# A change to a kernel

A Trainium2 kernel in Tile. Each change is traced through the code before it is run; then its result is given, and at the end why.

## The inputs

From the reference program:

~~~python
D_MODEL = 1024
BATCH = 1
SEQ = 256
DEPTH = 2
N_EVEN = (DEPTH + 1) // 2
N_ODD = DEPTH // 2
RMS_EPS = 1e-6
A_HEADS = 8
A_KV_HEADS = 2
A_HEAD_DIM = 64
A_WINDOW = 128
B_HEADS = 4
B_KEY_DIM = 64
B_VAL_DIM = 128
B_GATE_RANK = 16
B_GATE_TAU = 16.0
B_CHUNK = 64
C_HEADS = 8
C_HEAD_DIM = 128
C_BLOCK = 256
C_TOPK = 3
C_ROW_BLOCK = 128
REL_BUCKETS = 32
REL_MAX_DIST = 128
REL_HEADS = 8
MOE_GROUPS = 4
MOE_EXPERTS_PER_GROUP = 8
MOE_EXPERTS = MOE_GROUPS * MOE_EXPERTS_PER_GROUP
MOE_TOPK = 2
MOE_HIDDEN = 512
MOE_ROW_BLOCK = 128
EVEN_SPLITS = (A_HEADS * A_HEAD_DIM, A_KV_HEADS * A_HEAD_DIM, A_KV_HEADS * A_HEAD_DIM,
               B_HEADS * B_KEY_DIM, B_HEADS * B_KEY_DIM, B_HEADS * B_VAL_DIM,
               B_HEADS * B_VAL_DIM, B_GATE_RANK)
EVEN_IN = sum(EVEN_SPLITS)
EVEN_MIX = A_HEADS * A_HEAD_DIM + B_HEADS * B_VAL_DIM
ODD_MIX = C_HEADS * C_HEAD_DIM
DEPTH_2 = 1
NSA_HEADS = 8
NSA_KV_GROUPS = 2
NSA_HEAD_DIM = 64
CMP_LEN = 32
CMP_STRIDE = 16
def setup_inputs(seed=0):
    out = dict(first_inputs(seed))
    for name, value in second_inputs(seed + 1).items():
        if name != "x":
            out[name + "_2"] = value
    return out
def setup_inputs(seed=0):
    import zlib
    import numpy as np
    out = dict(_drawn_inputs(seed))
    spreads = {}
    factors = {'a_q_norm': 3.801,
     'a_k_norm': 2.677,
     'a_sinks': 3.364,
     'c_q_norm': 8.0,
     'c_k_norm': 5.949,
     'moe_b_group': 4.232,
     'moe_b_expert': 3.59,
     'attn_norm_2': 5.194,
     'cmp_pos_2': 28.352,
     'hg_norm_2': 32.728,
     'ffn_norm_2': 11.629,
     'b_grp_2': 9.439,
     'b_rtr_2': 35.191,
     'final_norm_2': 26.838}
    for name, (base, spread) in spreads.items():
        noise = np.random.default_rng([zlib.crc32(name.encode()), seed]).standard_normal(out[name].shape)
        drawn = base * np.exp(spread * noise) if base else spread * noise
        out[name] = jnp.asarray(drawn.astype(out[name].dtype))
    for name, factor in factors.items():
        out[name] = (out[name] * factor).astype(out[name].dtype)
    return out
~~~

## The kernel

This version passes the check below. Parts that the changes do not touch are left out, as marked.

~~~python
import math
from contextlib import ExitStack
import numpy as np
import concourse.bass as bass
import concourse.tile as tile
from concourse import mybir
FT = mybir.dt.float32
FR = mybir.dt.float32r
I32 = mybir.dt.int32
U32 = mybir.dt.uint32
AF = mybir.ActivationFunctionType
OP = mybir.AluOpType
AX = mybir.AxisListType
PSUM = bass.MemoryType.PSUM
DRAM = bass.MemoryType.DRAM
P = 128
D = 1024
KC = D // P
T = 256
NT = T // P
EPS = 1e-6
NEG = -1e30
E = 32
# ... lines 24 to 29 stand in the diff
    i = np.arange(P)
    c = {}
    sel = np.zeros((P, 16), f)
# ... lines 33 to 37 left out
    c["k_main"] = np.concatenate([
        np.eye(P, dtype=f),
        (i[:, None] < i[None, :]).astype(f),
        np.ones((P, P), f),
        np.arange(CAP, dtype=f)[None].repeat(P, 0),
# ... lines 43 to 66 left out
    lv.append(np.eye(P, dtype=bool))
# ... lines 68 to 97 left out
    add = np.where(cm, 0, NEG).astype(f)
    add[:, :, 15] = 2 * NEG
    c["k_cmp"] = np.concatenate([add.reshape(P, -1), cm.astype(f).reshape(P, -1)], 1)
# ... lines 101 to 110 left out
class Net:
    def __init__(self, tc, ctx, A, out):
        self.tc, self.nc, self.A, self.out = tc, tc.nc, A, out
# ... lines 114 to 117 left out
        self.ps = pool("ps", 8, space=PSUM)
# ... lines 119 to 121 left out
        self.free, self.reserve, self.wanted = RING, 0, []
# ... lines 123 to 126 left out
        self.ident = km[:, 0:128]
        self.ltri = km[:, 128:256]
        self.ones = km[:, 256:384]
        self.iota = km[:, 384:448]
# ... lines 131 to 135 left out
        self.fp = self.fb.enter_context(tc.tile_pool(name="first", bufs=1, side="right"))
        self.rb = ExitStack()
        self.rp = self.rb.enter_context(tc.tile_pool(name="rows", bufs=1, side="right"))
        self.ga = self.fp.tile([P, D], FT, name="ga")
# ... lines 140 to 142 left out
    def slot(self, dtype=FT):
        assert self.free > 0
        self.free -= 1
        self.reserve = max(0, self.reserve - 1)
        return self.ring.tile([P, SLOT], dtype, name="slot", tag="slot")
# ... lines 148 to 155 left out
    def release(self, n=1, reserve=0):
        self.free += n
        self.reserve += reserve
        while self.wanted and self.free > 0:
            self.wanted.pop(0)()
        self.pump()
# ... lines 162 to 171 left out
                t = self.ring.tile([P, SLOT], FT, name="slot", tag="slot")
# ... lines 173 to 215 left out
    def psum(self, shape=(P, 512)):
        return self.ps.tile(list(shape), FT, name="ps", tag="ps")
    def copy(self, out, in_, eng=None):
        if eng is None:
            self.flip ^= 1
            eng = "av"[self.flip]
        if eng == "a":
            self.nc.scalar.copy(out, in_)
        else:
            self.nc.vector.tensor_copy(out, in_)
# ... lines 226 to 228 left out
    def mm(self, out, lhsT, rhs, start, stop):
        self.nc.tensor.matmul(out, lhsT=lhsT, rhs=rhs, start=start, stop=stop)
# ... lines 231 to 235 left out
    def tr(self, out, in_):
        n = in_.shape[0]
        self.nc.tensor.transpose(out, in_, self.ident[:n, :n])
    def setup(self, first):
        nc, A, c = self.nc, self.A, self.cp
# ... lines 241 to 267 left out
        A, r = self.A, self.rows[l]
# ... lines 269 to 271 left out
    def plan_mod(self, l, v, h):
        src = self.A["ada_w"][l].rearrange("(p k) n -> p k n", k=KC)[:, 4 * h:4 * h + 4, v * D:(v + 1) * D]
# ... lines 274 to 277 left out
    def mods(self, l, v, hs):
# ... lines 279 to 288 left out
        def add():
# ... lines 290 to 295 left out
    def mix(self, gen, total, mods):
        at = [(i + 1) * total // (len(mods) + 1) for i in range(len(mods))]
        mods = list(mods)
# ... lines 299 to 344 left out
    def affine(self, out, p, k, eng):
        na, nb = self.coef
        a = na[:, k:k + 1]
        if eng == "a":
            if nb is None:
                self.nc.scalar.activation(out, p, AF.Copy, scale=a)
            else:
                self.nc.scalar.activation(out, p, AF.Identity, scale=a, bias=nb[:, k:k + 1])
        elif nb is None:
            self.nc.vector.tensor_scalar(out, p, a, None, op0=OP.mult)
        else:
            self.nc.vector.tensor_scalar(out, p, a, nb[:, k:k + 1], op0=OP.mult, op1=OP.add)
    def transpose_x(self, r, mid=None, warm=0):
# ... lines 358 to 363 left out
        xv = self.x.rearrange("q t (p k) -> q t k p", k=KC)
# ... lines 365 to 373 left out
    def begin_mixer(self, turned=None, mid=None):
# ... lines 375 to 378 left out
        self.hh, self.hl = (self.slot(FR).rearrange("p (k q) -> p k q", k=KC) for i in range(2))
        for k0, p in zip(range(0, KC, 2), turned):
# ... lines 381 to 383 left out
            hh, hl = self.hh[:, k0:k0 + 2], self.hl[:, k0:k0 + 2]
# ... lines 385 to 392 left out
    def prep(self, most=9):
        nc = self.nc
        while self.cq and len(self.ready) < min(most, len(self.wbufs) - 1):
# ... lines 396 to 403 left out
            src = w[:, k:k + 2]
# ... lines 405 to 435 left out
    def hact(self):
        return [(self.hh[:, k], self.hl[:, k]) for k in range(KC)]
    def slab_tm(self, n, sink):
        return self.slab(self.hact(), KC, [[(t, 0, n, lambda p, t=t: sink(t, p)) for t in range(NT)]])
    def slab_fm(self, m, sink):
        return self.slab(self.hact(), KC, [[(None, P * i, P, lambda p, i=i: sink(i, p)) for i in range(m)]])
    def out_sink(self, t, n, gate, last):
        nc = self.nc
        def sink(p):
            sl = slice(512 * n, 512 * n + 512)
            xs = self.x[:, t, sl]
            if gate:
                tmp = self.cp.tile([P, 512], FT, name="junk", bufs=2)
                nc.vector.tensor_mul(tmp, p, self.ga[:, sl])
# ... lines 450 to 455 left out
    def out_half(self, act, gate):
        return self.slab(act, 4, [[(t, 0, 512, self.out_sink(t, n, gate, False)) for t in range(NT)] for n in range(2)])
    def out_last(self, act, gate):
# ... lines 459 to 461 left out
        self.hT = self.slot().rearrange("p (k q) -> p k q", k=KC)
        for t in range(NT):
            for n in range(2):
# ... lines 465 to 475 left out
                self.out_sink(t, n, gate, True)(p)
# ... lines 477 to 481 left out
    def plan_cols(self, key, w, c0, n):
        src = w.rearrange("(p k) n -> p k n", k=KC)[:, :, c0:c0 + n]
        m = KC if n * KC <= SLOT else 4
        for i in range(KC // m):
            self.plan((key, i), lambda t, i=i: [(t, src[:, m * i:m * i + m])], [m, n])
        self.chunks[key] = [((key, k // m), k % m, k % m == m - 2) for k in range(0, KC, 2)]
    def plan_rows(self, key, w, grouped=False):
        for i in range(2):
            ws = w[:, 512 * i:512 * i + 512]
            if grouped:
                src = ws.rearrange("(g r d) n -> g d r n", g=2, d=64)
                self.plan((key, i), lambda t, src=src: [(t[64 * g:64 * g + 64], src[g]) for g in range(2)], [4, 512])
            else:
                src = ws.rearrange("(k p) n -> p k n", p=P)
                self.plan((key, i), lambda t, src=src: [(t, src)], [4, 512])
        self.chunks[key] = [((key, i), k, k == 2) for i in range(2) for k in (0, 2)]
    def bias_setup(self, g):
        nc, A = self.nc, self.A
# ... lines 500 to 504 left out
        bm = g.tile([8, 2, 384], FT, name="bm", tag="st")
# ... lines 506 to 509 left out
        for i in range(2):
            nc.vector.tensor_add(bm[:, i], bm[:, i], p)
        nc.scalar.dma_start(self.bvec.rearrange("i h u -> h i u"), bm)
# ... lines 513 to 519 stand in the diff
        self.mm(p, self.fl, raw[:, 2 * j:2 * j + 2, :], True, True)
        self.copy(out[:, 2 * j:2 * j + 2, :], p.rearrange("q (h s) -> q h s", h=2))
    def bias_tile(self, i, out, raw):
        self.bias_load(i, raw)
        yield (0.0, 23.4)
        for j in range(4):
            self.bias_flip(out, raw, j)
            yield (0.86, 0.0)
        self.flag("bias", 0.0)
    def head_norm(self, pool, qk, heads, hd, tag):
# ... lines 530 to 536 left out
        nc.vector.tensor_reduce(ssq, sq.rearrange("p (h d) -> p h d", h=heads), axis=AX.X, op=OP.add)
        self.rstd(r, ssq, hd)
        nc.vector.tensor_mul(qk, qk, r[:, :, None].to_broadcast([P, heads, hd]))
    def plan_even(self):
        A = self.A
# ... lines 542 to 548 left out
        rest = [(i // 6, i % 6, h) for i in range(2, 8) for h in range(2)]
        self.ev = []
        for n in EVEN:
            self.ev.append(rest[:n])
            rest = rest[n:]
# ... lines 554 to 565 left out
    def even_setup(self, g):
        nc, A = self.nc, self.A
# ... lines 568 to 572 left out
        nc.scalar.dma_start(gb, A["b_gate_bias"][0].rearrange("(h p) -> p h", p=P), allow_slow_non_contiguous=True)
        self.onw = g.tile([P, P], FT, name="onw")
        nc.scalar.dma_start(self.onw, A["b_out_norm"].to_broadcast([P, P]))
# ... lines 576 to 584 left out
        nc.scalar.dma_start(sk, A["a_sinks"].to_broadcast([P, 8]))
        self.gc, self.sc_ = (wab, gup, gb, scan, mk), (nw, sk)
    def gate_split(self, g):
        wab = self.gc[0]
        wh = g.tile([P, KC, 16], FR, name="wabh")
        wl = g.tile([P, KC, 16], FR, name="wabl")
# ... lines 591 to 593 left out
    def gla(self, g, q):
        nc, A = self.nc, self.A
# ... lines 596 to 614 left out
        nc.scalar.activation(e, e, AF.Exp, scale=-1.0)
# ... lines 616 to 623 left out
        nc.scalar.activation(en, b, AF.Exp, scale=-1.0)
# ... lines 625 to 658 left out
        st = g.tile([P, 3, 2, P], FT, name="st", tag="st")
# ... lines 660 to 710 left out
        self.release(4, reserve=1)
    def swa(self, g, bias, sc):
        nc, A = self.nc, self.A
# ... lines 714 to 736 left out
    def swa_tile(self, g, n):
        nc = self.nc
        yield ("sw", "bias")
        if True:
            qT, kT, sk, bias, sc, va = self.sw
            s0 = 0 if n else P
            wd = T - s0
# ... lines 744 to 787 left out
            sl = slice(P * n, P * n + P)
            yield (("out", 2),)
            self.split(self.o[0][:, :, sl], self.o[1][:, :, sl], po.rearrange("p (r q) -> p r q", r=4))
        self.flag(("oa", n), 1.5)
    def even(self, coeffs):
        nc = self.nc
        with self.tc.tile_pool(name="even", bufs=1, reuse_waits="tile") as g:
            setup = self.bias_setup(g)
            self.setup(lambda: next(setup))
            self.reserve = 10
# ... lines 798 to 805 left out
            self.weights(["e_qa", "e_ka", "e_qb", "e_vb", "e_rb", "e_oa", "e_ob"], [self.slot(FR) for i in range(4)])
# ... lines 807 to 809 left out
            nc.gpsimd.tensor_scalar(self.nw[:, 0:1], self.nw[:, 0:1], 128 ** -0.5, None, op0=OP.mult)
            bias, sc = (self.slot().rearrange("p (h s) -> p h s", h=8) for i in range(2))
            q = [self.slot() for i in range(2)]
# ... lines 813 to 824 left out
            def s_rb(t, p):
                nc.scalar.activation(self.gs[:, t], p, AF.Silu)
                gv = self.gs[:, t].rearrange("p (h d) -> p h d", h=4)
                nc.gpsimd.tensor_mul(gv, gv, self.onw[:, None, :].to_broadcast([P, 4, P]))
# ... lines 829 to 837 left out
            def stream():
                yield from self.slab_tm(512, s_qa)
                def use_att():
                    s = self.slot()
                    self.att, self.ob = s[:, :1024], s[:, 1024:]
                    self.flag("att", 0.7)
                def use_vb():
                    s = self.slot()
# ... lines 846 to 857 left out
                self.release(2)
# ... lines 859 to 862 left out
                self.release(2)
                yield from self.mix(self.out_half([(self.o[0][:, r], self.o[1][:, r]) for r in range(4)], True), 8, self.ev[5])
                self.release()
# ... lines 866 to 868 left out
                yield ("ob",)
                yield from self.out_last([(self.o[2][:, r], self.o[3][:, r]) for r in range(4)], True)
# ... lines 871 to 877 stand in the diff
        wo = A["odd_w_out"][0]
        self.od = [[(1, 2, 0)], [(1, 2, 1)], [(1, 3, 0), (1, 3, 1)], [(1, 4, 0), (1, 4, 1)], [], [(1, 5, 0), (1, 5, 1)]]
# ... lines 880 to 887 left out
    def odd(self, coeffs):
        nc, A, tc = self.nc, self.A, self.tc
        with tc.tile_pool(name="odd", bufs=1, reuse_waits="tile") as g:
            nw = self.nw
            self.weights([("o", x) for x in (2, 0, 4, 3, 1, 5)] + [("oo", 0), ("oo", 1)],
                         [self.slot(FR) for i in range(4)])
            self.begin_mixer(mid=self.prep)
            sa = [self.slot() for i in range(2)]
# ... lines 896 to 898 left out
            self.want(lambda: R.update(v=self.slot().rearrange("p (t n) -> p t n", t=NT)))
# ... lines 900 to 912 left out
            def transposed(s):
                dst, col = (kT[s - 2], 1) if s >= 2 else (qT[s], 0)
                for t in range(NT):
# ... lines 916 to 918 left out
                    for h in range(4):
                        self.tr(p[:, P * h:P * h + P], qk[:, h])
                    nc.vector.tensor_scalar(dst[:, :, P * t:P * t + P], p.rearrange("p (h q) -> p h q", h=4),
                                            nw[:, col:col + 1], None, op0=OP.mult)
                    yield (0.9, 1.0)
                self.flag(("T", s))
            def head(h):
# ... lines 926 to 935 left out
                for n in range(NT):
                    nc.vector.tensor_tensor_reduce(sc[:, rng[n]], p[:, rng[n]], self.bias1[:, h, (0 if n else P):], 1.0,
                                                   -3e38, OP.add, OP.max, accum_out=mx[:, n:n + 1])
                nc.vector.tensor_scalar(mx, mx, -1.0, None, op0=OP.mult)
# ... lines 940 to 944 left out
                for n in range(NT):
                    nc.vector.tensor_scalar(sc[:, rng[n]], sc[:, rng[n]], den[:, n:n + 1], None, op0=OP.mult)
                yield (0.0, 0.8)
                p = self.psum((P, w))
                for b in range(3):
                    self.tr(p[:, P * b:P * b + P], sc[:, P * b:P * b + P])
# ... lines 951 to 962 left out
            def stream():
# ... lines 964 to 973 left out
                self.release(2)
# ... lines 975 to 980 left out
                yield tuple(("o", h) for h in range(4, 8))
                self.release(3, reserve=1)
# ... lines 983 to 989 stand in the diff
        self.plan_cols("n_kv", w, 512, 512)
        self.plan_cols("n_kw", w, 1024, 280)
# ... lines 992 to 1002 left out
    def rope(self, g, out, raw, n, co, si, rot, scale):
        nc = self.nc
        w = raw.shape[-1]
        pr = raw.shape[0]
        for j0 in range(0, n, 2):
# ... lines 1008 to 1011 left out
            self.mm(p, rot, raw[:, j0:j1], True, True)
            cb = co[:, None, :].to_broadcast([pr, m, w])
            sb = si[:, None, :].to_broadcast([pr, m, w])
            tmp = self.cp.tile([P, 512], FT, name="junk", bufs=2)
            tv = tmp.rearrange("p (m w) -> p m w", m=2)[:pr, :m, :w]
            nc.vector.scalar_tensor_tensor(tv, pv, scale, sb, op0=OP.mult, op1=OP.mult)
            nc.vector.scalar_tensor_tensor(out[:, j0:j1], raw[:, j0:j1], scale, cb, op0=OP.mult, op1=OP.mult)
            nc.vector.tensor_add(out[:, j0:j1], out[:, j0:j1], tv)
    def second_setup(self, g):
        nc, A = self.nc, self.A
        self.S = {}
        for nm, src, shape in (
                ("k_rope", A["k_rope"], [P, 2 * T]), ("k_ropec", A["k_ropec"], [64, 60]), ("k_rot", A["k_rot"], [P, P]),
                ("k_csel", A["k_csel"], [30, P]), ("k_vmask", A["k_vmask"], [P, 512]),
                ("pos", A["cmp_pos_2"][0].rearrange("(l q) d -> l (q d)", q=2), [16, P]),
                ("k_cmp", A["k_cmp"], [P, 64]), ("k_causal", A["k_causal"], [P, T]), ("k_scan", A["k_scan"], [P, T]),
# ... lines 1028 to 1034 stand in the diff
        rp, rc, rot, csel, pos, vmk = (self.S[k] for k in ("k_rope", "k_ropec", "k_rot", "k_csel", "pos", "k_vmask"))
        co, si = rp[:, :T], rp[:, T:]
        vmk = vmk.rearrange("p (a b c) -> p a b c", a=4, b=2)
# ... lines 1038 to 1044 left out
        self.tr(p, pos)
# ... lines 1046 to 1051 left out
        for x in range(2):
            for j in range(2):
                nc.gpsimd.tensor_add(ab[:, x, j], bv[:, j],
                                     posT[:, None, None, 8 * x:8 * x + 8].to_broadcast([P, 2, 16, 8]))
# ... lines 1056 to 1083 left out
        for r in range(4):
            nc.vector.tensor_mul(vrv[:, r], vmk[:, r], rep[:, None, :].to_broadcast([P, 2, 64]))
# ... lines 1086 to 1089 left out
        for b in range(2):
            for gg in range(2):
                for par in range(2):
                    src = ks[64 * gg:64 * gg + 64, b]
                    dst = kd[64 * par:64 * par + 64, b, gg]
                    if par:
                        nc.scalar.copy(dst, src)
                    else:
                        nc.gpsimd.tensor_copy(dst, src)
# ... lines 1099 to 1104 left out
    def nsa_attn(self, g, s):
        nc, A = self.nc, self.A
        N = self.N
        cmk, cau = self.S["k_cmp"], self.S["k_causal"]
# ... lines 1109 to 1112 left out
        for n in range(NT):
            s0 = 0 if n else P
            wd = T - s0
# ... lines 1116 to 1182 left out
            sl = slice(P * n, P * n + P)
# ... lines 1184 to 1188 left out
        self.release(3, reserve=2)
    def hgrn(self, g, q8):
        nc, A = self.nc, self.A
# ... lines 1192 to 1287 left out
        st = q8[0][:, :1536].rearrange("p (c h v) -> p c h v", c=3, h=4)
# ... lines 1289 to 1327 left out
        self.release(5, reserve=2)
    def second(self, coeffs):
        nc, tc = self.nc, self.tc
        with tc.tile_pool(name="sec", bufs=1, reuse_waits="tile") as g:
# ... lines 1332 to 1394 left out
            def s_hg(t, p):
# ... lines 1396 to 1398 left out
                nc.gpsimd.tensor_mul(gv, gv, self.hn[:, None, :].to_broadcast([P, 4, P]))
# ... lines 1400 to 1418 left out
            def stream():
# ... lines 1420 to 1432 left out
                self.mg = [self.slot().rearrange("p (c t) -> p c t", c=8) for i in range(2)]
                for j in range(4):
                    yield from self.slab_fm(4, s_mg(j))
                self.release(2)
                yield from branch(self.o[:2], 0)
                self.release()
                self.prep()
                yield ("hg",)
                self.mx = [self.slot(FR).rearrange("p (c t) -> p c t", c=8) for i in range(2)]
                yield from branch(self.o[2:], 1)
                self.release(3, reserve=1)
                coeffs()
                yield (5.0, 0.0)
                m = [(self.mx[0][:, k], self.mx[1][:, k]) for k in range(8)]
# ... lines 1447 to 1453 stand in the diff
            for nm, w in (("g", w1), ("u", w3)):
                for i in range(4):
                    src = w[2 * p + i % 2].rearrange("(p k) n -> p k n", k=KC)[:, i // 2 * 4:i // 2 * 4 + 4]
                    self.plan((l, nm, p, i), lambda t, src=src: [(t, src)], [4, 512])
            for i in range(4 if p == E // 2 - 1 else 0):
                src = [w2[2 * p + j].rearrange("(p k) n -> p k n", k=4)[:, :, 256 * i:256 * i + 256] for j in range(2)]
                self.plan((l, "d", p, i), lambda t, src=src: [(t[:, 4 * j:4 * j + 4], src[j]) for j in range(2)], [8, 256])
            for i in range(4 if p < E // 2 - 1 else 0):
                src = w2[2 * p + i % 2].rearrange("(p k) n -> p k n", k=4)[:, i // 2 * 2:i // 2 * 2 + 2]
                self.plan((l, "d", p, i), lambda t, src=src: [(t, src)], [2, D])
    def router(self, l):
        nc = self.nc
# ... lines 1466 to 1475 stand in the diff
        na, nb = self.coef
        bc = lambda a: a[:, :, None].to_broadcast([P, KC, 36])
        if nb is not None:
            tmp = self.cp.tile([P, 512], FT, name="junk", bufs=2)
            w, b = tmp[:, :KC * 36].rearrange("p (k n) -> p k n", k=KC), tmp[:, KC * 36:KC * 36 + 36]
            nc.vector.tensor_mul(w, self.wr, bc(nb))
            nc.vector.tensor_reduce(b, w.rearrange("p k n -> p n k"), axis=AX.X, op=OP.add)
        nc.vector.tensor_mul(self.wr, self.wr, bc(na))
        yield
        if nb is not None:
            p = self.psum((P, 36))
            self.mm(p, self.ones, b, True, True)
            nc.vector.tensor_add(self.br, self.br, p)
        yield
    def route_turn(self, t):
        xv = self.x.rearrange("q t (p k) -> q t k p", k=KC)
        for k0 in (0, 4):
            p = self.psum().rearrange("d (k q) -> d k q", k=4)
            for k in range(4):
                self.tr(p[:, k], xv[:, t, k0 + k])
            self.copy(self.hT[:, k0:k0 + 4, P * t:P * t + P], p, "av"[k0 // 4])
    def route_logits(self, t):
        if t == 0:
            self.lp = self.psum((P, NT, 36))
        for k in range(KC):
            self.mm(self.lp[:, t], self.hT[:, k, P * t:P * t + P], self.wr[:, k], k == 0, k == KC - 1)
    def route(self, g, r, mods):
        nc = self.nc
        lg = g.tile([P, NT, 36], FT, name="lg")
        for t in range(NT):
            nc.vector.scalar_tensor_tensor(lg[:, t], self.lp[:, t], r[:, t:t + 1], self.br, op0=OP.mult, op1=OP.add)
        late = self.mods(mods[0][0], mods[0][1], (0, 1)) if mods else None
        self.warm(1 if mods else 5)
        gl = lg[:, :, 0:4]
        el = lg[:, :, 4:36]
        def first_max(v, n, tie, nm):
            m = g.tile([P, NT], FT, name="m" + nm)
            oh = g.tile([P, NT, n], FT, name="oh" + nm)
            i = g.tile([P, NT], FT, name="i" + nm)
            bc = lambda a: a[:, :, None].to_broadcast([P, NT, n])
            tb = tie[:, None, :].to_broadcast([P, NT, n])
            nc.vector.tensor_reduce(m, v, axis=AX.X, op=OP.max)
            nc.vector.tensor_tensor(oh, v, bc(m), op=OP.is_lt)
            nc.vector.scalar_tensor_tensor(oh, oh, 64.0, tb, op0=OP.mult, op1=OP.add)
            nc.vector.tensor_reduce(i, oh, axis=AX.X, op=OP.min)
            nc.vector.tensor_tensor(oh, tb, bc(i), op=OP.is_equal)
# ... lines 1522 to 1524 left out
        gb = goh[:, :, :, None].to_broadcast([P, NT, 4, 8])
        nc.vector.tensor_mul(em, el.rearrange("p t (g e) -> p t g e", g=4), gb)
        ei = g.tile([P, NT, 8], FT, name="ei")
        nc.vector.tensor_reduce(ei, em.rearrange("p t g e -> p t e g"), axis=AX.X, op=OP.add)
        m1, o1 = first_max(ei, 8, self.tie8, "1")
        nc.vector.scalar_tensor_tensor(ei, o1, -3e38, ei, op0=OP.mult, op1=OP.add)
        m2, o2 = first_max(ei, 8, self.tie8, "2")
        mk = g.tile([P, NT, E], FT, name="mk")
        v4 = lambda a: a.rearrange("p t (g e) -> p t g e", g=4)
        r4 = lambda a: a[:, :, None, :].to_broadcast([P, NT, 4, 8])
        ob = g.tile([P, NT, 8], FT, name="ob")
        nc.vector.tensor_add(ob, o1, o2)
        nc.vector.tensor_mul(v4(mk), gb, r4(ob))
        p = self.psum((P, NT, E))
        self.mm(p[:, 0], self.ltri, mk[:, 0], True, True)
        self.mm(p[:, 1], self.ones, mk[:, 0], True, False)
        self.mm(p[:, 1], self.ltri, mk[:, 1], False, True)
        self.warm(1)
        rk = g.tile([P, NT, E], FT, name="rk")
        nc.vector.scalar_tensor_tensor(rk, p, 1.0, mk, op0=OP.add, op1=OP.mult)
        nc.vector.tensor_scalar(rk, rk, -1.0, None, op0=OP.add)
        wt = g.tile([P, NT, E], FT, name="wt")
        ti = g.tile([1, 1], I32, name="ti")
        def finish():
            ge = g.tile([P, NT, 4], FT, name="ge")
            pg = g.tile([P, NT], FT, name="pgr")
            top = g.tile([P, 1], FT, name="top")
            nc.vector.tensor_reduce(top, rk.rearrange("p t e -> p (t e)"), axis=AX.X, op=OP.max)
            p = self.psum((1, P))
            self.mm(p, top, self.ident, True, True)
            nc.vector.tensor_sub(m2, m2, m1)
            nc.scalar.activation(m2, m2, AF.Exp)
            nc.vector.tensor_sub(ge, gl, gm[:, :, None].to_broadcast([P, NT, 4]))
            nc.scalar.activation(ge, ge, AF.Exp)
            tm = g.tile([1, 1], FT, name="tm")
            nc.vector.tensor_reduce(tm, p, axis=AX.X, op=OP.max)
            nc.vector.tensor_copy(ti, tm)
            nc.vector.tensor_scalar(m1, m2, 1.0, None, op0=OP.add)
            nc.vector.tensor_reduce(pg, ge, axis=AX.X, op=OP.add)
            nc.vector.tensor_mul(m1, m1, pg)
# ... lines 1565 to 1567 left out
            for i, (o, m) in enumerate(((o1, m1), (o2, m2))):
                nc.vector.tensor_mul(ow[:, i], o, m[:, :, None].to_broadcast([P, NT, 8]))
            nc.vector.tensor_add(ow[:, 0], ow[:, 0], ow[:, 1])
            nc.vector.tensor_mul(v4(wt), gb, r4(ow[:, 0]))
        return rk, wt, ti, finish, late
    def warm(self, n):
# ... lines 1574 to 1576 left out
        for i in range(n):
            self.mm(p[:, :476], self.ident, self.km, True, True)
    def overflow(self, g, l, hT, h, rk, wt, ti, w1, w3, w2, gate):
        nc, tc = self.nc, self.tc
        wd = self.dp.tile([E, P, NT], FT, name="wd", tag="wd")
        rv = nc.values_load(ti, min_val=0, max_val=T, skip_runtime_bounds_check_because="rank < T")
        with tc.If(rv >= CAP):
# ... lines 1584 to 1603 stand in the diff
                    for j in range(2):
                        c0 = P * hc + 64 * j
                        for p, w, tag in zip(pp, (w1, w3), ("hh", "ht")):
                            c = chunk(tag).rearrange("p (k n) -> p k n", k=KC)
                            nc.scalar.dma_start(c, w[bass.ds(e, 1)].rearrange("e (p k) n -> (e p) k n", k=KC)
                                                [:, :, c0:c0 + 64])
                            for k in range(KC):
                                self.mm(p[64 * j:64 * j + 64], c[:, k], hT[:, k], k == 0, k == KC - 1)
                    nc.scalar.activation(ho[:, hc], pp[0], AF.Silu)
                    nc.vector.tensor_mul(ho[:, hc], ho[:, hc], pp[1])
                for nq in range(8):
                    c = chunk(("hh", "ht")[nq % 2]).rearrange("p (k n) -> p k n", k=4)
                    nc.scalar.dma_start(c, w2[bass.ds(e, 1)].rearrange("e (k p) n -> (e p) k n", p=P)
                                        [:, :, P * nq:P * nq + P])
                    for t in range(NT):
                        p = self.psum((P, P))
                        for hc in range(4):
                            self.mm(p, ho[:, hc, P * t:P * t + P], c[:, hc], hc == 0, hc == 3)
                        tmp = g.tile([P, 512], FT, name="sg", bufs=2)
                        nc.vector.tensor_scalar(tmp[:, :P], p, wc[:, t:t + 1], None, op0=OP.mult)
                        if gate:
                            nc.vector.tensor_mul(tmp[:, :P], tmp[:, :P], self.ga[:, P * nq:P * nq + P])
                        xs = self.x[:, t, P * nq:P * nq + P]
                        nc.vector.tensor_add(xs, xs, tmp[:, :P])
    def moe(self, l, mods, start, coeffs, slots, fill=None):
        nc, tc = self.nc, self.tc
# ... lines 1630 to 1681 stand in the diff
                    if k == 3 and mid is not None:
                        mid()
                if nm == "g":
                    sg = g.tile([P, 512], FT, name="sg", bufs=2)
# ... lines 1686 to 1696 stand in the diff
                    self.tr(ps[:, P * k:P * k + P], st["hh", p][:, k])
# ... lines 1698 to 1705 stand in the diff
                    ws = [self.get(key) for key in keys]
                    for n in range(2):
                        for k in range(2):
                            for s in range(2):
                                self.mm(pn[n][64 * s:64 * s + 64], st["ht", p][:, 2 * i + k, 64 * s:64 * s + 64],
                                        ws[s][:, k, 512 * n:512 * n + 512], i + k == 0, i + k == 2)
# ... lines 1712 to 1730 stand in the diff
                    w = self.get((l, "d", p, n))
                    for k in range(4):
                        for s in range(2):
# ... lines 1734 to 1748 stand in the diff
                        self.square(t, n, T)
                    if l == 2:
                        (nc.gpsimd, nc.vector)[n % 2].tensor_mul(fo[:, :, sl], xs, fw[:, None, sl].to_broadcast([P, NT, T]))
                for n in range(4):
                    piece(n)
                    if n:
                        add(n - 1)
                add(3)
            onehot(0)
            finish()
            gather(0)
# ... lines 1760 to 1781 stand in the diff
                    if p:
                        combine(p - 1, 0)
                    else:
                        gather_w(0)
                        start()
                        if l == 2:
# ... lines 1788 to 1794 stand in the diff
                        combine(p - 1, 1)
                if fill is not None:
                    fill(p)
                (down_last if last else down)(p)
                if p == NP - 2:
# ... lines 1800 to 1803 left out
        A = self.A
# ... lines 1805 to 1812 left out
    def final(self, o):
        nc = self.nc
        r = self.x_rstd(4)
        for t in range(NT):
            for n in range(2):
                sl = slice(512 * n, 512 * n + 512)
                if n:
                    nc.vector.tensor_scalar(o[:, t, sl], o[:, t, sl], r[:, t:t + 1], None, op0=OP.mult)
                else:
                    nc.scalar.activation(o[:, t, sl], o[:, t, sl], AF.Copy, scale=r[:, t:t + 1])
                (nc.scalar, nc.sync)[n].dma_start(self.out[0, P * t:P * t + P, sl], o[:, t, sl])
def body(tc, A, out):
    with ExitStack() as ctx:
# ... lines 1826 to 1833 left out
        n.reserve = 6
# ... lines 1835 to 1864 left out
    "w_br_nsa_2", "w_br_hg_2", "w_out_2", "ffn_norm_2", "w_grp_2", "b_grp_2", "w_rtr_2", "b_rtr_2",
    "w_gate_2", "w_up_2", "w_down_2", "final_norm_2",
]
# ... lines 1868 to 1874 stand in the diff
         for k, a in arrays.items()}
    out = nc.dram_tensor("out", (1, T, D), FT, kind="ExternalOutput").ap()
# ... lines 1877 to 1880 left out
~~~

## The check

Each version is built for the chip and then run in the instruction-level simulator with its race detector on. The run must end, and the outputs must be finite and agree with the reference within bounds. A version can fail by a data race, a semaphore race, a deadlock, NaN or inf, wrong values, a read of memory that it has not written, or a refusal by the build. The simulator fills memory that was never written with NaN and refuses most reads of bytes that still belong to an earlier tile. Tile gives a tile its slot at its first write; tiles of one tag take their slots in the order in which the code first writes them, while other ready work may be reordered; a deadlock over slots is found when the kernel is built.

## Change 1, to the kernel above

~~~diff
--- before.py
+++ after.py
@@ -24,6 +24,7 @@
 CAP = 64
 RING = 18
 SLOT = 2048
+SCRATCH = 2048
 EVEN = (1, 1, 4, 1, 1, 2, 2)
 def host_constants():
     f = np.float32
@@ -513,7 +514,7 @@
         yield
     def bias_load(self, i, raw):
         v = self.bvec
-        self.nc.gpsimd.dma_start(raw, bass.AP(tensor=v.tensor, offset=v.offset + i * 8 * 384,
+        self.nc.scalar.dma_start(raw, bass.AP(tensor=v.tensor, offset=v.offset + i * 8 * 384,
                                               ap=[[1, P], [384, 8], [1, T]]))
     def bias_flip(self, out, raw, j):
         p = self.psum()
@@ -871,7 +872,7 @@
             self.weave(self.gla(g, q), self.bias_tile(0, bias, sc), self.swa(g, bias, sc),
                        self.swa_tile(g, 1), self.swa_tile(g, 0),
                        stream())
-        self.release(5, reserve=1)
+        self.release(5, reserve=2)
     def plan_odd(self):
         A = self.A
         w = A["odd_w_in"][0]
@@ -983,7 +984,7 @@
                 yield from self.out_last([(self.o[0][:, h], self.o[1][:, h]) for h in range(4, 8)], True)
             self.qkt = {}
             self.weave(*[transposed(s) for s in (2, 0, 3, 1)], *[head(h) for h in range(8)], stream())
-        self.release(6, reserve=1)
+        self.release(6, reserve=2)
     def plan_second(self):
         A = self.A
         w = A["w_in_2"][0]
@@ -1028,7 +1029,7 @@
                 ("hn", A["hg_norm_2"].to_broadcast([P, P]), [P, P]),
                 ("ll", A["hg_lb_logits_2"].rearrange("l (h p) -> (l h) p", p=P), [8, P])):
             self.S[nm] = g.tile(shape, FT, name=nm)
-            nc.gpsimd.dma_start(self.S[nm], src)
+            nc.scalar.dma_start(self.S[nm], src)
     def nsa_prep(self, g):
         nc, A = self.nc, self.A
         N = self.N
@@ -1447,7 +1448,7 @@
                 yield from self.out_half(m[:4], False)
                 yield from self.out_last(m[4:], False)
             self.weave(self.nsa_prep(g), self.nsa_attn(g, sc), self.hgrn(g, q8), stream())
-        self.release(6, reserve=1)
+        self.release(6, reserve=2)
     def plan_moe(self, l):
         _, w1, w3, w2, _ = self.moe_args(l)
         for p in range(E // 2):
@@ -1466,10 +1467,10 @@
         wg, bg, we, be = self.moe_args(l)[0]
         wr = self.cp.tile([P, KC, 36], FT, name="wr", tag="wr")
         br = self.cp.tile([P, 36], FT, name="br", tag="br")
-        nc.gpsimd.dma_start(wr[:, :, 0:4], wg.rearrange("(p k) n -> p k n", k=KC), allow_slow_non_contiguous=True)
-        nc.gpsimd.dma_start(wr[:, :, 4:36], we.rearrange("(p k) n -> p k n", k=KC), allow_slow_non_contiguous=True)
-        nc.gpsimd.dma_start(br[:, 0:4], bg.to_broadcast([P, 4]))
-        nc.gpsimd.dma_start(br[:, 4:36], be.to_broadcast([P, 32]))
+        nc.scalar.dma_start(wr[:, :, 0:4], wg.rearrange("(p k) n -> p k n", k=KC), allow_slow_non_contiguous=True)
+        nc.scalar.dma_start(wr[:, :, 4:36], we.rearrange("(p k) n -> p k n", k=KC), allow_slow_non_contiguous=True)
+        nc.scalar.dma_start(br[:, 0:4], bg.to_broadcast([P, 4]))
+        nc.scalar.dma_start(br[:, 4:36], be.to_broadcast([P, 32]))
         self.wr, self.br = wr, br
     def route_setup(self):
         nc = self.nc
@@ -1584,20 +1585,21 @@
             wv = g.tile([P, NT, E], FT, name="wv")
             nc.vector.tensor_scalar(wv, rk, float(CAP), None, op0=OP.is_ge)
             nc.vector.tensor_mul(wv, wv, wt)
-            nc.gpsimd.dma_start(wd.rearrange("e p t -> p t e"), wv, allow_slow_non_contiguous=True)
+            nc.scalar.dma_start(wd.rearrange("e p t -> p t e"), wv, allow_slow_non_contiguous=True)
             if gate:
                 self.gate_coeffs(l, 5)
             for t in range(NT):
                 for k0 in (0, 4):
                     p = self.psum().rearrange("d (k q) -> d k q", k=4)
                     for k in range(4):
-                        self.tr(p[:, k], h[:, t, k0 + k])
+                        for i, part in enumerate(h):
+                            self.mm(p[:, k], part[:, t, k0 + k].bitcast(FT), self.ident, i == 0, i == 1)
                     for k in range(4):
                         self.affine(hT[:, k0 + k, P * t:P * t + P], p[:, k], k0 + k, "v")
             with tc.For_i(0, E, 1) as e:
                 wc = g.tile([P, NT], FT, name="wc")
                 nc.scalar.dma_start(wc, wd[bass.ds(e, 1)].rearrange("e p t -> (e p) t"))
-                ho = g.tile([P, 4, T], FT, name="y")
+                ho = g.tile([P, KC, T], FT, name="xg")[:, 0:4]
                 chunk = lambda tag: g.tile([P, 512], FT, name=tag)
                 for hc in range(4):
                     pp = [self.psum((P, T)), self.psum((P, T))]
@@ -1630,52 +1632,58 @@
         _, w1, w3, w2, gate = self.moe_args(l)
         with tc.tile_pool(name="moe", bufs=1, reuse_waits="tile") as g:
             hT = self.hT
-            h = self.slot().rearrange("p (t k q) -> p t k q", t=NT, k=KC)
+            hh, hl = (self.slot(FR).rearrange("p (t k q) -> p t k q", t=NT, k=KC) for i in range(2))
             r = self.x_rstd()
             self.route_turn(1)
             self.route_logits(1)
             xv = self.x.rearrange("q t (p k) -> q t k p", k=KC)
-            nc.scalar.activation(h[:, 0], xv[:, 0], AF.Copy, scale=r[:, 0:1])
-            nc.gpsimd.tensor_scalar(h[:, 1], xv[:, 1], r[:, 1:2], None, op0=OP.mult)
+            for t in range(NT):
+                nc.scalar.activation(hh[:, t], xv[:, t], AF.Copy, scale=r[:, t:t + 1])
+                nc.gpsimd.scalar_tensor_tensor(hl[:, t], xv[:, t], r[:, t:t + 1], hh[:, t].bitcast(FT),
+                                               op0=OP.mult, op1=OP.subtract)
             rk, wt, ti, finish, late = self.route(g, r, mods)
             NP = E // 2
             st = {}
             if l == 2:
                 fw = self.rows[1]
-            bc = lambda a, p: a[:, :, 2 * p:2 * p + 2, None].to_broadcast([P, NT, 2, CAP])
-            def onehot(p):
-                u = g.tile([P, NT, 2, CAP], FT, name="u", bufs=2)
-                nc.vector.tensor_tensor(u, self.iota[:, None, None, :].to_broadcast([P, NT, 2, CAP]), bc(rk, p),
+            bc = lambda a, e, n: a[:, :, e:e + n, None].to_broadcast([P, NT, n, CAP])
+            def onehot(j):
+                u = g.tile([P, NT, 4, CAP], FR, name="u", bufs=2)
+                nc.vector.tensor_tensor(u, self.iota[:, None, None, :].to_broadcast([P, NT, 4, CAP]), bc(rk, 4 * j, 4),
                                         op=OP.is_equal)
-                st["u", p] = u
+                st["u", j] = u
             def weighted(p):
-                uw = g.tile([P, NT, 2, CAP], FT, name="uw", bufs=2)
-                nc.vector.tensor_mul(uw, st["u", p], bc(wt, p))
+                uw = g.tile([P, NT, 2, CAP], FT, name="uw")
+                u = st["u", p // 2][:, :, p % 2 * 2:p % 2 * 2 + 2].bitcast(FT)
+                nc.vector.tensor_mul(uw, u, bc(wt, 2 * p, 2))
                 st["uw", p] = uw
-            def gather(p):
-                xg = g.tile([P, KC, P], FT, name="xg")
-                m = 4 if p else 2
-                for k0 in range(0, KC, m):
-                    ps = self.psum((P, P * m))
-                    for k in range(m):
+            def gather(j):
+                xg = g.tile([P, KC, 2 * P], FT, name="xg")
+                u = st["u", j].rearrange("p t a s -> p t (a s)")
+                for k0 in range(0, KC, 2):
+                    ps = self.psum().rearrange("p (k s) -> p k s", k=2)
+                    for k in range(2):
                         for t in range(NT):
-                            self.mm(ps[:, P * k:P * k + P], h[:, t, k0 + k], st["u", p][:, t], t == 0, t == NT - 1)
-                    for k in range(m):
-                        self.affine(xg[:, k0 + k], ps[:, P * k:P * k + P], k0 + k, "av"[k0 // m % 2])
-                st["xg", p] = xg
+                            for i, part in enumerate((hh, hl)):
+                                self.mm(ps[:, k], part[:, t, k0 + k], u[:, t], t + i == 0, t + i == 2)
+                    for k in range(2):
+                        self.affine(xg[:, k0 + k], ps[:, k], k0 + k, "av"[k])
+                st["xg"] = xg
             def gather_w(p):
                 ps = self.psum((P, T))
                 for t in range(NT):
                     self.tr(ps[:, P * t:P * t + P], st["uw", p][:, t].rearrange("p a s -> p (a s)"))
-                pg = g.tile([P, T], FT, name="pg", bufs=2)
-                self.copy(pg, ps, "a")
-                st["pg", p] = pg
+                pg = g.tile([P, T], FR, name="pg", bufs=2)
+                nc.vector.tensor_scalar(pg, ps, 0.0, None, op0=OP.is_gt)
+                ws = g.tile([P, 1], FT, name="ws", bufs=2)
+                nc.vector.tensor_reduce(ws, ps, axis=AX.X, op=OP.add)
+                st["pg", p], st["ws", p] = pg, ws
             def up(p, nm, mid=None):
                 ps = self.psum()
                 for k in range(KC):
                     keys = [(l, nm, p, k // 4 * 2 + s) for s in range(2)]
                     for s in range(2):
-                        self.mm(ps[64 * s:64 * s + 64], st["xg", p][:, k, 64 * s:64 * s + 64],
+                        self.mm(ps[64 * s:64 * s + 64], st["xg"][:, k, p % 2 * P + 64 * s:p % 2 * P + 64 * s + 64],
                                 self.get(keys[s])[:, k % 4], k == 0, k == KC - 1)
                     if k % 4 == 3:
                         self.done(*keys)
@@ -1686,11 +1694,11 @@
                     nc.scalar.activation(sg, ps, AF.Silu)
                     st["sg", p] = sg
                 else:
-                    hh = g.tile([P, 512], FT, name="hh").rearrange("p (k s) -> p k s", k=4)
-                    nc.vector.tensor_mul(hh.rearrange("s k p -> s p k"),
-                                         st["sg", p].rearrange("s (p k) -> s p k", k=4),
-                                         ps.rearrange("s (p k) -> s p k", k=4))
-                    st["hh", p] = hh
+                    ha = g.tile([P, 512], FT, name="hh").rearrange("p (k s) -> p k s", k=4)
+                    nc.vector.scalar_tensor_tensor(ha.rearrange("s k p -> s p k"),
+                                                   st["sg", p].rearrange("s (p k) -> s p k", k=4), st["ws", p],
+                                                   ps.rearrange("s (p k) -> s p k", k=4), op0=OP.mult, op1=OP.mult)
+                    st["hh", p] = ha
             def turn(p):
                 ps = self.psum()
                 for k in range(4):
@@ -1698,8 +1706,19 @@
                 ht = g.tile([P, 512], FT, name="ht").rearrange("p (k s) -> p k s", k=4)
                 self.copy(ht, ps.rearrange("p (k s) -> p k s", k=4), "v")
                 st["ht", p] = ht
+            def parts(p, sl, ps):
+                if sl.start == 0:
+                    st["y", p] = [g.tile([P, D], FR, name=nm) for nm in ("yh", "yl")]
+                yh, yl = (y[:, sl] for y in st["y", p])
+                if gate:
+                    y = g.tile([P, 512], FT, name="sg", bufs=2)[:, :sl.stop - sl.start]
+                    nc.vector.tensor_mul(y, ps, self.ga[:, sl])
+                    nc.scalar.copy(yh, y)
+                    nc.gpsimd.tensor_sub(yl, y, yh.bitcast(FT))
+                else:
+                    nc.scalar.copy(yh, ps)
+                    nc.vector.tensor_sub(yl, ps, yh.bitcast(FT))
             def down(p):
-                y = g.tile([P, D], FT, name="y")
                 pn = [self.psum(), self.psum()]
                 for i in range(2):
                     keys = [(l, "d", p, 2 * i + s) for s in range(2)]
@@ -1712,19 +1731,15 @@
                     self.done(*keys)
                 for n, ps in enumerate(pn):
                     sl = slice(512 * n, 512 * n + 512)
-                    if gate:
-                        nc.vector.tensor_mul(y[:, sl], ps, self.ga[:, sl])
-                    else:
-                        self.copy(y[:, sl], ps, "av"[n])
-                st["y", p] = y
+                    parts(p, sl, ps)
             def combine(p, t):
                 for n in range(2):
                     ps = self.psum()
                     sl = slice(512 * n, 512 * n + 512)
-                    self.mm(ps, st["pg", p][:, P * t:P * t + P], st["y", p][:, sl], True, True)
+                    for i, y in enumerate(st["y", p]):
+                        self.mm(ps, st["pg", p][:, P * t:P * t + P], y[:, sl], i == 0, i == 1)
                     nc.vector.tensor_add(self.x[:, t, sl], self.x[:, t, sl], ps)
             def down_last(p):
-                y = g.tile([P, D], FT, name="y")
                 def piece(n):
                     sl = slice(T * n, T * n + T)
                     ps = self.psum((P, T))
@@ -1734,15 +1749,13 @@
                             self.mm(ps[64 * s:64 * s + 64], st["ht", p][:, k, 64 * s:64 * s + 64], w[:, 4 * s + k],
                                     k == 0, k == 3)
                     self.done((l, "d", p, n))
-                    if gate:
-                        nc.vector.tensor_mul(y[:, sl], ps, self.ga[:, sl])
-                    else:
-                        self.copy(y[:, sl], ps, "a")
+                    parts(p, sl, ps)
                 def add(n):
                     sl = slice(T * n, T * n + T)
                     ps = self.psum().rearrange("p (t n) -> p t n", t=NT)
                     for t in range(NT):
-                        self.mm(ps[:, t], st["pg", p][:, P * t:P * t + P], y[:, sl], True, True)
+                        for i, y in enumerate(st["y", p]):
+                            self.mm(ps[:, t], st["pg", p][:, P * t:P * t + P], y[:, sl], i == 0, i == 1)
                     xs = self.x[:, :, sl]
                     nc.vector.tensor_add(xs, xs, ps)
                     for t in range(NT):
@@ -1760,22 +1773,22 @@
             if late is not None:
                 late()
             self.pump()
-            self.overflow(g, l, hT, h, rk, wt, ti, w1, w3, w2, gate)
+            self.overflow(g, l, hT, (hh, hl), rk, wt, ti, w1, w3, w2, gate)
             self.release()
             weighted(0)
             for p in range(NP):
                 last = p == NP - 1
                 if last:
-                    self.reserve += slots
+                    self.reserve += max(0, slots - 2)
                     if l == 2:
                         fo = self.slot().rearrange("p (t d) -> p t d", t=NT)
                 else:
-                    onehot(p + 1)
+                    if p % 2:
+                        onehot(p // 2 + 1)
                     weighted(p + 1)
                 if last:
                     up(p, "g", lambda: combine(p - 1, 0))
                     up(p, "u", lambda: combine(p - 1, 1))
-                    self.release()
                     turn(p)
                 else:
                     up(p, "g")
@@ -1788,7 +1801,10 @@
                             nc.scalar.dma_start(fw, self.A["final_norm_2"].rearrange("(o n) -> o n", o=1)
                                                 .to_broadcast([P, D]))
                     up(p, "u")
-                    gather(p + 1)
+                    if p % 2:
+                        gather(p // 2 + 1)
+                        if p == NP - 3:
+                            self.release(2, reserve=min(2, slots))
                     gather_w(p + 1)
                     turn(p)
                     if p:
@@ -1868,7 +1884,7 @@
 def kernel(**inputs):
     import concourse.bacc as bacc
     from concourse.bass_utils import run_bass_kernel_spmd
-    nc = bacc.Bacc("TRN2", target_bir_lowering=False, num_devices=1)
+    nc = bacc.Bacc("TRN2", target_bir_lowering=False, num_devices=1, dynamic_dma_scratch_size=SCRATCH)
     arrays = {k: np.ascontiguousarray(inputs[k]) for k in INPUTS}
     arrays.update(host_constants())
     A = {k: nc.dram_tensor(k, a.shape, mybir.dt.from_np(a.dtype), kind="ExternalInput").ap()
~~~

### Trace

1. Diff, hunk by hunk.
- `SCRATCH = 2048` is added and later passed as `dynamic_dma_scratch_size`.
- `bias_load`, the `second_setup` loads, the four `wr`/`br` loads and the `wd` store move from the gpsimd queue to the scalar queue.
- Three mixer-end releases change `reserve=1` to `reserve=2`.
- `overflow`: `h` becomes a pair, transposed by two accumulating matmuls; `ho` moves from tag `y` to tag `xg`, with shape [P, 8, 256] sliced to 0:4.
- `moe`: `h` splits into `hh`, `hl` (two ring slots). `u` covers four experts. `uw` drops from 2 buffers to 1. `xg` becomes [P, 8, 256] and serves two pairs.
- `gather_w`: `pg` becomes a 0/1 matrix in FR, and the weight moves to `ws` [P, 1].
- `up`: indexes `xg` by `p % 2` and multiplies by `ws`.
- `parts`: new, with tiles `yh`, `yl`; `combine` and `add` accumulate two products.
- Driver loop: `onehot`/`gather` run on odd p, and the two slots are released at p = 13.

2. Scalar-queue DMAs. `raw`, `self.S[nm]`, `wr`, `br` and `wd` keep their tiles and access patterns. None casts, since both sides are fp32. For direct copies like these, the Trainium skill's DMA page ties only casting and accumulation to GpSimd, so the scalar queue is legal. In `bias_load`, DRAM is the source and `raw` an ordinary SBUF destination. Semaphores come from Tile.

3. Scratch size. 2048 is smaller than before, which frees space. Whether any gpsimd DMA remains in omitted lines cannot be told. Every printed one is moved.

4. Overflow transposes. `part[:, t, k0 + k]` is [128 tokens, 128 features]; times `ident` it gives [features, tokens]. i = 0 starts and i = 1 stops, with both operands FT through the bitcast. The groups k = 0..3 are sequential in one bank, so a later start clears bits of finished groups only. The sum is hi + lo, the old value.

5. Split. `hh` is written by ACT in FR, then `hl = x*r - hh` on gpsimd, all in SBUF. PSUM is not involved, and `r[:, t:t + 1]` is a [P, 1] scalar. Two slots are taken here and two are returned by `self.release(2, ...)` at p = NP - 3 = 13. The last `gather` is at p = 13 (13//2+1 = 7), just before that release. The remaining `self.release()` after `overflow` is the one for `hT`.

6. One-hots. Before the loop comes j = 0 (experts 0..3). p = 1 makes j = 1; p = 13 makes j = 7 (experts 28..31). p = 14 is even, so it makes none, and `weighted(15)` reads `st["u", 7]` columns 2..3, already written. At p = 0, `weighted(1)` reads `u` 0, columns 2..3. With two buffers, `u` j+2 comes well after the last read of `u` j. Indices hold.

7. Gather. The output is `ps[:, k]` of 256 columns, two per 2 KiB bank. Products run (t,i) = (0,0), (0,1), (1,0), (1,1); start is only at sum 0 and stop only at sum 2. Both operands are FR. `xg` columns `p % 2 * P + 64 * s` match expert order inside `(a s)`.

8. `uw` with one buffer: does `weighted(1)` strand `gather_w(0)`? At p = 0 the code writes `uw` 1 before `self.tr(... st["uw", 0] ...)`. The first write of `uw` 1 waits for those transposes. They need only `uw` 0, the identity and a PSUM slot, and the PSUM tiles ahead of them belong to `up(0, "g")`, which reads `xg` and weights. Nothing there needs `uw` 1, so other ready work can go ahead and the wait ends. From p = 1 on, `gather_w(p)` has run in trip p - 1. This is no cycle by itself.

9. `pg` and `ws`. Each slot row has at most one token, so the row sum is its weight and `is_gt 0` is the one-hot. An underflowed weight gives zero either way. In `up`, the partition is the slot, matching `ws`. One PSUM input (`ps`) is used per vector instruction. The down projection is linear, so scaling early is equivalent.

10. `parts`. `yh` and `yl` are allocated at `sl.start == 0`. `combine(p - 1, 1)` precedes `down(p)`, so one buffer suffices. With no gate, ACT reads `ps` and then DVE reads it; DVE also needs `yh`, which orders them. With a gate, gpsimd sees SBUF only. `sg` has two buffers, and `st["sg", p]` is read before `down(p)` takes more.

11. `ho` under tag `xg`. Which `xg` is alive when `overflow` runs? The calls stand in this order: `onehot(0)`, `finish()`, `gather(0)`, `late()`, `self.pump()`, `self.overflow(...)`. `gather(0)` has `xg = g.tile([P, KC, 2 * P], FT, name="xg")`, written by `affine`. The pool is `tile_pool(name="moe", bufs=1, ...)` and no `bufs` is given, so tag `xg` has one slot. Its readers are `up(0, ...)` and `up(1, ...)`, through `st["xg"][:, k, p % 2 * P + ...]`, all after `overflow` in the code.

12. Inside the `If`, `nc.scalar.activation(ho[:, hc], pp[0], AF.Silu)` is the first write of the second `xg` tile. It needs the slot that `gather(0)` holds, and that slot is freed only after the last matmul of `up(1, "u")`. Before the change `ho` had tag `y`, with no tile live at that point, so this conflict is new.

13. Can `up(0)` and `up(1)` run ahead of the block, as in step 8? They take `self.psum()` tiles, tag `ps`. `overflow` takes `ps` tiles earlier in the code (`pp`, and `p` for each `nq`), and tiles of one tag are first written in code order. The `p` tiles of the `nq` loop multiply `ho`, so they cannot be written until `ho` has its slot. The tiles of `up(0)` queue behind them. Tag `hh` orders the same way, with `chunk("hh")` before `ha`. The `If` is also scheduled as one unit, so it cannot pause halfway for later work. The chain is: `ho` waits for `xg` 0, its release waits for `up(1)`, that waits for PSUM order, and that waits for `overflow`. It is a closed cycle.

14. Does the runtime condition `rv >= CAP` avoid it? Slots are assigned when the kernel is built, whichever way the branch goes, so data cannot spare it.

15. Remaining: `reserve` changes alter prefetch counts only. Parts of that bookkeeping are omitted, and no printed line makes it fail earlier.

16. Weighing. The arithmetic, flags and operand placement trace clean. The one certain fault is the shared single-buffer tag `xg` between the live gathered tile and `ho`, met on every schedule at slot allocation. The expected failure is a slot deadlock found by the build.

Verdict before the run: it deadlocks (chance of passing: 7 in 100).

### Result

The version was refused by the build.

~~~text
ValueError: I-1487: Engine Pool is invalid for TensorScalarPtr instruction. Must be DVE. A scalar_tensor_tensor runs only on the Vector engine (DVE), and the compiler refuses the program. Use nc.vector.scalar_tensor_tensor
  line 1894, in kernel: body(tc, A, out)
  line 1858, in body: n.moe(0, n.ev[6], start0, lambda: n.norm_coeffs(1, 6, 0, 1), 8,
  line 1642, in moe: nc.gpsimd.scalar_tensor_tensor(hl[:, t], xv[:, t], r[:, t:t + 1], hh[:, t].bitcast(FT),
~~~

## Trying a fix

The message refuses a `TensorScalarPtr` instruction on engine Pool, at line 1642 in `moe`, reached from line 1858 in `body` (its call is printed only in part) and line 1894 in `kernel`. Change 1 set it off by writing `hl` with `nc.gpsimd.scalar_tensor_tensor`; the old `tensor_scalar` there was accepted. The repair can compute `x * r - hh` on the Vector engine; no other printed `scalar_tensor_tensor` is on Pool. The build stopped before slots were judged, so steps 11 to 13 still hold: `ho` asks for the single `xg` slot while `gather(0)` holds it for `up(0)` and `up(1)`, whose PSUM tiles queue behind those of `overflow`. `ho` needs a tag free there. `yh` has the same 4 KiB per partition and is first used in `down(0)`.

~~~diff
--- before.py
+++ after.py
@@ -1600,5 +1600,5 @@
                 wc = g.tile([P, NT], FT, name="wc")
                 nc.scalar.dma_start(wc, wd[bass.ds(e, 1)].rearrange("e p t -> (e p) t"))
-                ho = g.tile([P, KC, T], FT, name="xg")[:, 0:4]
+                ho = g.tile([P, 4, T], FT, name="yh")
                 chunk = lambda tag: g.tile([P, 512], FT, name=tag)
                 for hc in range(4):
@@ -1640,5 +1640,5 @@
             for t in range(NT):
                 nc.scalar.activation(hh[:, t], xv[:, t], AF.Copy, scale=r[:, t:t + 1])
-                nc.gpsimd.scalar_tensor_tensor(hl[:, t], xv[:, t], r[:, t:t + 1], hh[:, t].bitcast(FT),
+                nc.vector.scalar_tensor_tensor(hl[:, t], xv[:, t], r[:, t:t + 1], hh[:, t].bitcast(FT),
                                                op0=OP.mult, op1=OP.subtract)
             rk, wt, ti, finish, late = self.route(g, r, mods)
~~~

The Vector engine accepts this instruction, and all its operands are in SBUF, so the split keeps its values. `ho` and `yh` both take 1024 four-byte elements, so the space total does not grow, and no `yh` tile is live during `overflow`. Risks left are the slot counts with two ring slots held, the single `uw` buffer, space in left-out pools, and any remaining Pool DMA under the smaller scratch. The printed order favours a pass. Chance of passing: 71 in 100.

The patched version passed the check.

The run confirms that the build accepts both new lines and that the values hold; the patched version was not run on a chip. The patch cures the engine refusal. It gives up computing `hl` on Pool, so that work now shares the Vector engine with `route`. The `ho` hunk was not run alone, so the pass does not prove that tag `xg` would have deadlocked. No other printed line needs the mend.

## Why change 1 failed

The rule is that a `scalar_tensor_tensor` belongs to the Vector engine, wherever its operands lie. It comes from the build's message.

Neither the memory nor the [P, 1] scalar decides it. Before the change these lines were protected because Pool ran only `nc.gpsimd.tensor_scalar(h[:, 1], xv[:, 1], r[:, 1:2], None, op0=OP.mult)`, which has the same kind of scalar but no second tensor to subtract.

On a chip. The build refuses this version, so no program exists and nothing reaches a chip.

The trace in hindsight. Step 5 went wrong. It wrote "`hl = x*r - hh` on gpsimd, all in SBUF. PSUM is not involved", and judged that line by memory and scalar shape without asking whether Pool accepts the instruction. The printed code gave a warning: `rope`, `first_max` and `route` all use `nc.vector.scalar_tensor_tensor`, while the gpsimd arithmetic printed in the kernel before the change is `tensor_scalar`, `tensor_mul` and `tensor_add`.

Step 16 then called the arithmetic and operand placement clean and put the deadlock first. Tile schedules on leaving the context, and this illegal instruction was refused during tracing, before any slot deadlock could be found.

The cycle of steps 11 to 14 agrees with the printed order, but no run tested it. The patched version does not have it, because `ho` now shares its tag with `yh`, which is first written in `down(0)`, after `overflow`.

To carry over. When a change puts a fused operation such as `scalar_tensor_tensor` on `nc.gpsimd`, check that engine and instruction pair itself, besides the operands' memory. An engine refusal at tracing also comes before any deadlock that scheduling would find.
